# A change to a kernel

A Trainium2 kernel in Tile. Each change is traced through the code before it is run; then its result is given, and at the end why.

## The inputs

From the reference program:

~~~python
D_MODEL = 1024
BATCH = 1
SEQ = 1024
DEPTH = 1
HEAD_DIM = 64
N_FOX_HEADS = 8
N_SB_HEADS = 8
FOX_WIDTH = N_FOX_HEADS * HEAD_DIM
SB_WIDTH = N_SB_HEADS * HEAD_DIM
MIX_WIDTH = FOX_WIDTH + SB_WIDTH
IN_COLS = 3 * FOX_WIDTH + 3 * SB_WIDTH + N_FOX_HEADS
Q_BLOCK = 128
N_MEM = 256
N_MEM_HEADS = 4
MEM_HEAD_DIM = D_MODEL // N_MEM_HEADS
D_FF = ((8 * D_MODEL // 3 + 255) // 256) * 256
CONV_WIDTH = 3
EPS = 1e-6
kernel_name = "hybrid_fox_stickbreak_memxattn_convffn"
_drawn_inputs = setup_inputs
def setup_inputs(seed: int = 0) -> dict:
    key = jax.random.key(seed)
    ks = jax.random.split(key, 24)
    f32 = jnp.float32
    def nrm(k, shape, fan_in):
        return jax.random.normal(k, shape, f32) * (fan_in ** -0.5)
    def gain(k, shape):
        return 1.0 + 0.02 * jax.random.normal(k, shape, f32)
    return {
        "x": jax.random.normal(ks[0], (BATCH, SEQ, D_MODEL), f32),
        "mem": jax.random.normal(ks[1], (BATCH, N_MEM, D_MODEL), f32),
        "attn_norm_g": gain(ks[2], (DEPTH, D_MODEL)),
        "w_in": nrm(ks[3], (DEPTH, D_MODEL, IN_COLS), D_MODEL),
        "b_forget": jnp.linspace(1.0, 6.0, N_FOX_HEADS, dtype=f32)[None, :]
                    + 0.1 * jax.random.normal(ks[4], (DEPTH, N_FOX_HEADS), f32),
        "fox_out_g": gain(ks[5], (DEPTH, FOX_WIDTH)),
        "sb_out_g": gain(ks[6], (DEPTH, SB_WIDTH)),
        "w_out": nrm(ks[7], (DEPTH, MIX_WIDTH, D_MODEL), MIX_WIDTH),
        "xattn_norm_g": gain(ks[8], (DEPTH, D_MODEL)),
        "mem_norm_g": gain(ks[9], (DEPTH, D_MODEL)),
        "w_mq": nrm(ks[10], (DEPTH, D_MODEL, D_MODEL), D_MODEL),
        "w_mkv": nrm(ks[11], (DEPTH, D_MODEL, 2 * D_MODEL), D_MODEL),
        "w_mo": nrm(ks[12], (DEPTH, D_MODEL, D_MODEL), D_MODEL),
        "ffn_norm_g": gain(ks[13], (DEPTH, D_MODEL)),
        "w_up": nrm(ks[14], (DEPTH, D_MODEL, 2 * D_FF), D_MODEL),
        "conv_w": nrm(ks[15], (DEPTH, CONV_WIDTH, 2 * D_FF), CONV_WIDTH),
        "conv_b": 0.02 * jax.random.normal(ks[16], (DEPTH, 2 * D_FF), f32),
        "w_down": nrm(ks[17], (DEPTH, D_FF, D_MODEL), D_FF),
        "final_norm_g": gain(ks[18], (D_MODEL,)),
    }
def setup_inputs(seed=0):
    import zlib
    import numpy as np
    out = dict(_drawn_inputs(seed))
    spreads = {}
    factors = {'attn_norm_g': 2.669,
     'fox_out_g': 5.226,
     'sb_out_g': 5.088,
     'xattn_norm_g': 8.0,
     'mem_norm_g': 8.0,
     'ffn_norm_g': 4.772,
     'conv_b': 4.984,
     'final_norm_g': 2.903}
    for name, (base, spread) in spreads.items():
        noise = np.random.default_rng([zlib.crc32(name.encode()), seed]).standard_normal(out[name].shape)
        drawn = base * np.exp(spread * noise) if base else spread * noise
        out[name] = __import__('jax').numpy.asarray(drawn.astype(out[name].dtype))
    for name, factor in factors.items():
        out[name] = (out[name] * factor).astype(out[name].dtype)
    return out
~~~

## The kernel

This version passes the check below.

~~~python
from contextlib import ExitStack
import concourse.bass as bass
import concourse.tile as tile
from concourse import mybir
from concourse._compat import with_exitstack
from concourse.masks import make_identity
F32 = mybir.dt.float32
F32R = mybir.dt.float32r
BF16 = mybir.dt.bfloat16
AF = mybir.ActivationFunctionType
ALU = mybir.AluOpType
AX = mybir.AxisListType
PSUM = bass.MemoryType.PSUM
DRAM = bass.MemoryType.DRAM
P = 128
D = 1024
KC = D // P
S = 1024
TB = S // P
NMEM = 256
FF = 2816
NFB = FF // P
HD = 64
STAGE = 99
NEG = -1.0e30
EPS = 1.0e-6
KINDS = ("s", "f")
C_ATTN = 0
C_OUTG = 8
C_XATTN = 16
C_MEM = 24
C_FFN = 32
C_CW = 40
C_CB = C_CW + 3 * 2 * NFB
NPCOL = C_CB + 2 * NFB
@with_exitstack
def hybrid_block(ctx, tc, x, mem, w, wf, pcol, bfg, fing, out):
    nc = tc.nc
    V, A, G, T = nc.vector, nc.scalar, nc.gpsimd, nc.tensor
    const = ctx.enter_context(tc.tile_pool(name="const", bufs=1))
    small = ctx.enter_context(tc.tile_pool(name="small", bufs=4))
    dram = ctx.enter_context(tc.tile_pool(name="dram", bufs=1, space=DRAM))
    x1_d = dram.tile([S, D], F32, name="x1_d")
    x2_d = dram.tile([S, D], F32, name="x2_d")
    a_d = [dram.tile([P, S], F32, name=f"a_d{n}") for n in range(NFB)]
    mT_d = dram.tile([P, 4096], F32R, name="mT_d")
    mix_d = [[dram.tile([P, S], F32R, name=f"mix_d{a}_{kc}") for kc in range(KC)] for a in range(2)]
    negc_d = dram.tile([8, S], F32, name="negc_d")
    ident = const.tile([P, P], F32, name="ident")
    make_identity(nc, ident)
    identb = const.tile([P, P], BF16, name="identb")
    V.tensor_copy(identb, ident)
    mask_f = const.tile([P, P], BF16, name="mask_f")
    mask_s = const.tile([P, P], BF16, name="mask_s")
    ones = const.tile([P, 1], F32, name="ones")
    V.memset(ones, 1.0)
    mhalf = const.tile([P, 8], F32, name="mhalf")
    V.memset(mhalf, -0.5)
    pc = const.tile([P, NPCOL], F32, name="pc")
    bf = const.tile([8, 1], F32, name="bf")
    wfh = const.tile([P, KC, 8], F32R, name="wfh")
    wfl = const.tile([P, KC, 8], F32R, name="wfl")
    def col(c):
        return pc[:, c:c + 1]
    A.preload_act_table_set("natural_log_exp_and_others")
    def rsqrt_mean(dst, ss, n, cnt):
        V.tensor_scalar(out=dst[:, :n], in0=ss[:, :n], scalar1=1.0 / cnt, scalar2=EPS,
                        op0=ALU.mult, op1=ALU.add)
        G.tensor_tensor(dst[:, :n], dst[:, :n], mhalf[:, :n], op=ALU.pow)
    def make_w(rp, wp):
        def get(i):
            hi = wp.tile([P, 1024], F32R, tag="whi", name=f"whi{i}")
            lo = wp.tile([P, 1024], F32R, tag="wlo", name=f"wlo{i}")
            for c in (slice(0, 512), slice(512, 1024)):
                raw = rp.tile([P, 512], F32, tag="wraw", name=f"wraw{i}", bufs=3)
                nc.sync.dma_start(raw, w[i, :, c])
                G.tensor_scalar(out=hi[:, c], in0=raw, scalar1=1.0, scalar2=0.0, op0=ALU.mult, op1=ALU.add)
                V.tensor_tensor(lo[:, c], raw, hi[:, c].bitcast(F32), op=ALU.subtract)
            return hi, lo
        return get
    def mm3(o, lt, rt, start, stop):
        T.matmul(o, lt[0], rt[0], start=start, stop=False)
        T.matmul(o, lt[0], rt[1], start=False, stop=False)
        T.matmul(o, lt[1], rt[0], start=False, stop=stop)
    def split(hi, lo, ps, scale):
        if isinstance(scale, float):
            A.activation(hi, ps, AF.Copy, scale=scale)
        else:
            A.activation(hi, ps, AF.Identity, scale=scale)
        V.scalar_tensor_tensor(out=lo, in0=ps, scalar=scale, in1=hi.bitcast(F32),
                               op0=ALU.mult, op1=ALU.subtract)
    def norm_half(src_tiles, gcol, hi, lo, pst, wk, n=4, tags=(("T", 2),), xtag="xn"):
        ss = small.tile([P, 4], F32, tag="ss", name="ss")
        rs = small.tile([P, 4], F32, tag="rs", name="rs")
        xn = []
        for j in range(n):
            xs = src_tiles[j]
            t = wk.tile([P, D], F32, tag=xtag, name="xn")
            A.activation(t, xs, AF.Square, accum_out=ss[:, j:j + 1])
            rsqrt_mean(rs[:, j:j + 1], ss[:, j:j + 1], 1, D)
            V.tensor_scalar(out=t, in0=xs, scalar1=rs[:, j:j + 1], scalar2=None, op0=ALU.mult)
            xn.append(t)
        for kc in range(KC):
            tg, nb = tags[kc % len(tags)]
            pt = pst.tile([P, 512], F32, tag=tg, name="ptn", bufs=nb)
            for j in range(n):
                T.transpose(pt[:, j * P:(j + 1) * P], xn[j][:, kc * P:(kc + 1) * P], ident)
            split(hi[kc], lo[kc], pt[:, :n * P], col(gcol + kc))
    ti = 0
    wp = ctx.enter_context(tc.tile_pool(name="wp", bufs=2, reuse_waits="tile"))
    getw = make_w(wp, wp)
    slot_pool = {}
    ta = ctx.enter_context(tc.tile_pool(name="ta", bufs=1, reuse_waits="tile"))
    tb_ = ctx.enter_context(tc.tile_pool(name="tb", bufs=1, side="right", reuse_waits="tile"))
    sqp = ctx.enter_context(tc.tile_pool(name="sqp", bufs=1, reuse_waits="tile"))
    slot_pool.update({0: ta, 3: ta, 1: tb_, 2: tb_})
    def slot(k, nm, kc=KC):
        t = slot_pool[k].tile([P, 4096], F32R, tag=f"t{k}", name=nm)
        return t.rearrange("p (k c) -> p k c", k=kc)
    qkp = {"s": ctx.enter_context(tc.tile_pool(name="qks", bufs=2, reuse_waits="tile"))}
    vp = ctx.enter_context(tc.tile_pool(name="vp", bufs=3, reuse_waits="tile"))
    def slot_list(k, nm, kc=KC):
        t = slot(k, nm, kc)
        return [t[:, i, :] for i in range(kc)]
    def half(k, l, nm):
        return slot_list(k, nm + "h"), slot_list(l, nm + "l")
    def eight(nm, n):
        t = [qkp["s"].tile([P, 1024], F32R, tag=g, name=f"{nm}_{g}{i}", bufs=b)
             for g, b, i in (("q", 2, 0), ("q", 2, 1), ("k1", 2, 0), ("k1", 2, 1), ("k2", 1, 0))]
        v5 = vp.tile([P, 2, 1024], F32R, tag="v", name=nm + "_v0")
        v7 = vp.tile([P, 2, 1024], F32R, tag="v", name=nm + "_v1")
        t += [v5[:, 0, :], v5[:, 1, :], v7[:, 0, :]]
        w_ = 4096 // n
        t = [x_[:, c:c + w_] for x_ in t for c in range(0, 1024, w_)]
        return t[:n], t[n:]
    att = ExitStack()
    ps = att.enter_context(tc.tile_pool(name="ps", bufs=2, space=PSUM, reuse_waits="tile"))
    hT = [half(0, 1, "h1_0"), half(2, 3, "h1_1")]
    with tc.tile_pool(name="nx", bufs=4, side="right", reuse_waits="tile") as nx:
        for th in range(2):
            xt = []
            for j in range(4):
                t = nx.tile([P, D], F32, tag="xin", name="xin")
                nc.sync.dma_start(t, x[(4 * th + j) * P:(4 * th + j + 1) * P, :])
                xt.append(t)
            if th == 0:
                nc.scalar.dma_start(pc, pcol)
                nc.scalar.dma_start(bf, bfg)
            norm_half(xt, C_ATTN, hT[th][0], hT[th][1], ps, nx, tags=(("T", 2), ("S", 3)))
        xt = []
        for j in range(2):
            t = nx.tile([P, D], F32, tag="xin", name="mrow")
            nc.sync.dma_start(t, mem[j * P:(j + 1) * P, :])
            xt.append(t)
        mT_ = nx.tile([P, KC, 512], F32R, name="mT0", bufs=1)
        norm_half(xt, C_MEM, *[[mT_[:, kc, a * NMEM:(a + 1) * NMEM] for kc in range(KC)] for a in range(2)], ps, nx, n=2, tags=(("T", 2), ("S", 3)))
        nc.sync.dma_start(mT_d.bitcast(F32), mT_.rearrange("p k c -> p (k c)").bitcast(F32))
        zb = nx.tile([P, P], F32, name="zb", bufs=1)
        V.memset(zb, 0.0)
        G.affine_select(out=mask_f, in_=zb, compare_op=ALU.is_ge, fill=NEG, base=0,
                        pattern=[[-1, P]], channel_multiplier=1)
        G.affine_select(out=mask_s, in_=zb, compare_op=ALU.is_ge, fill=NEG, base=-1,
                        pattern=[[-1, P]], channel_multiplier=1)
        wfr = nx.tile([P, KC, 8], F32, name="wfr", bufs=1)
        nc.scalar.dma_start(wfr, wf)
        A.activation(wfh, wfr, AF.Copy)
        V.tensor_tensor(wfl, wfr, wfh.bitcast(F32), op=ALU.subtract)
    qkp["f"] = att.enter_context(tc.tile_pool(name="qkf", bufs=2, reuse_waits="tile"))
    pp = att.enter_context(tc.tile_pool(name="pp", bufs=1, reuse_waits="tile"))
    sw = att.enter_context(tc.tile_pool(name="sw", bufs=2, reuse_waits="tile"))
    def forget():
        fz = sw.tile([8, S], F32, tag="aw", name="fz")
        fe = sw.tile([8, S], F32, tag="aw", name="fe")
        fc = pp.tile([8, S], F32, tag="p7", name="fc")
        for th in range(2):
            pf = ps.tile([P, 512], F32, tag="P", name="pf")
            for kc in range(KC):
                mm3(pf[:8, :], (wfh[:, kc, :], wfl[:, kc, :]),
                    (hT[th][0][kc], hT[th][1][kc]), kc == 0, kc == KC - 1)
            A.activation(fz[:, th * 512:(th + 1) * 512], pf[:8, :], AF.Identity, bias=bf)
        A.activation(fe, fz, AF.Abs)
        A.activation(fe, fe, AF.Exp, scale=-1.0)
        A.activation(fe, fe, AF.Ln, bias=1.0)
        V.tensor_scalar(out=fz, in0=fz, scalar1=-1.0, scalar2=0.0, op0=ALU.mult, op1=ALU.max)
        V.tensor_tensor_scan(out=fc, data0=fz, data1=fe, initial=0.0, op0=ALU.add, op1=ALU.add)
        nc.sync.dma_start(negc_d, fc)
    def load_v(pr):
        nonlocal ti
        w2 = [getw(ti), getw(ti + 1)]
        ti += 2
        vt = [vp.tile([P, TB, 2, 2 * HD], F32R, tag="v", name=f"v{pr}{a}") for a in range(2)]
        for tb in range(TB):
            pv = ps.tile([P, 512], F32, tag="P", name="pv")
            th, o = tb // 4, (tb % 4) * P
            for kc in range(KC):
                wv = [t.rearrange("p (k c) -> p k c", k=4)[:, kc % 4, :] for t in w2[kc // 4]]
                mm3(pv[:, :256], (hT[th][0][kc][:, o:o + P], hT[th][1][kc][:, o:o + P]),
                    wv, kc == 0, kc == KC - 1)
            p4 = pv[:, :256].rearrange("p (h d) -> p h d", h=4)
            for a in range(2):
                A.activation(vt[a][:, tb, :, :HD], p4[:, 2 * a:2 * a + 2, :], AF.Copy)
                V.tensor_tensor(vt[a][:, tb, :, HD:], p4[:, 2 * a:2 * a + 2, :],
                                vt[a][:, tb, :, :HD].bitcast(F32), op=ALU.subtract)
        return vt
    def load_qk(kind, pr):
        nonlocal ti
        qk, nm = qkp[kind], f"{kind}{pr}"
        qt = [qk.tile([P, S], F32R, tag="q", name=f"q{nm}{a}") for a in range(2)]
        k1 = [qk.tile([P, S], F32R, tag="k1", name=f"k1{nm}{a}") for a in range(2)]
        k2 = qk.tile([P, S], F32R, tag="k2", name=f"k2{nm}", bufs=1)
        r = [slice(0, HD), slice(HD, P)]
        for which in range(2):
            wt = [t.rearrange("p (k c) -> p k c", k=KC) for t in getw(ti)]
            ti += 1
            for th in range(2):
                pq = ps.tile([P, 512], F32, tag="P", name="pq")
                for kc in range(KC):
                    mm3(pq, (wt[0][:, kc, :], wt[1][:, kc, :]),
                        (hT[th][0][kc], hT[th][1][kc]), kc == 0, kc == KC - 1)
                c = slice(th * 512, (th + 1) * 512)
                for a in range(2):
                    if which == 0:
                        split(qt[a][r[a], c], qt[a][r[1 - a], c], pq[r[a], :], 0.125)
                    else:
                        A.activation(k1[a][r[a], c], pq[r[a], :], AF.Copy)
                        V.tensor_tensor(k2[r[a], c], pq[r[a], :], k1[a][r[a], c].bitcast(F32),
                                        op=ALU.subtract)
        for a in range(2):
            nc.scalar.dma_start(k1[a][r[1 - a], :].bitcast(F32), k1[a][r[a], :].bitcast(F32))
        return qt, k1, k2
    def scores(kind, i, a, q, k1, k2):
        w_ = P * (i + 1)
        outp = []
        for c0 in range(0, w_, 512):
            n = min(512, w_ - c0)
            st = ps.tile([P, 512], F32, tag="S", name="st", bufs=3)
            diag = c0 + n == w_
            r_ = slice(a * HD, (a + 1) * HD)
            lq = q[:, i * P:(i + 1) * P]
            T.matmul(st[:, :n], lq, k1[:, c0:c0 + n], start=True, stop=False)
            T.matmul(st[:, :n], lq[r_, :], k2[r_, c0:c0 + n], start=False, stop=not diag)
            if diag:
                T.matmul(st[:, n - P:n], identb, mask_f if kind == "f" else mask_s,
                         start=False, stop=True)
            outp.append((st, c0, n))
        return outp
    def fox_row(i, sts, p, negc):
        w_ = P * (i + 1)
        mx = small.tile([P, 2], F32, tag="mx", name="mx")
        for st, c0, n in sts:
            V.tensor_tensor_reduce(out=p[:, c0:c0 + n], in0=st[:, :n], in1=negc[:, c0:c0 + n],
                                   scale=1.0, scalar=-3.0e38, op0=ALU.add, op1=ALU.max,
                                   accum_out=mx[:, c0 // 512:c0 // 512 + 1])
        nm = small.tile([P, 1], F32, tag="nm", name="nm")
        V.tensor_scalar(out=nm, in0=mx[:, 0:1], scalar1=mx[:, 1:2] if len(sts) == 2 else -3.0e38,
                        scalar2=-1.0, op0=ALU.max, op1=ALU.mult)
        rsum = small.tile([P, 1], F32, tag="rsum", name="rsum")
        A.activation(p[:, :w_], p[:, :w_], AF.Exp, bias=nm, accum_out=rsum)
        V.reciprocal(rsum, rsum)
        G.tensor_scalar(out=p[:, :w_], in0=p[:, :w_], scalar1=rsum, scalar2=0.0,
                        op0=ALU.mult, op1=ALU.add)
    def sb_row(i, sts, p):
        w_ = P * (i + 1)
        p = p[:, :w_]
        a = sw.tile([P, S], F32, tag="aw", name="aw")[:, :w_]
        for st, c0, n in sts:
            A.activation(a[:, c0:c0 + n], st[:, :n], AF.Sigmoid, scale=-1.0)
            A.activation(p[:, c0:c0 + n], st[:, :n], AF.Sigmoid)
        V.tensor_tensor_scan(out=a[:, ::-1], data0=a[:, ::-1], data1=a[:, ::-1],
                             initial=1.0, op0=ALU.mult, op1=ALU.min)
        G.tensor_tensor(p[:, :w_ - 1], p[:, :w_ - 1], a[:, 1:], op=ALU.mult)
    def attend(kind, h, a, vt, hq, qkt, ost):
        q, k1, k2 = qkt[0][a], qkt[1][a], qkt[2]
        if kind == "f":
            negc = sw.tile([P, S], F32, tag="negc", name="negc", bufs=2)
            nc.sync.dma_start(negc, negc_d[h:h + 1, :].broadcast_to([P, S]))
        for g in range(2):
            rows = []
            for i in range(4 * g, 4 * g + 4):
                sts = scores(kind, i, a, q, k1, k2)
                p = pp.tile([P, P * (i + 1)], F32, tag=f"p{i}", name=f"p{i}")
                if kind == "f":
                    fox_row(i, sts, p, negc)
                else:
                    sb_row(i, sts, p)
                rows.append(p)
            po = ps.tile([P, 512], F32, tag="O", name="po", bufs=1)
            nkb = 4 * g + 4
            for kb in range(nkb):
                j0 = max(0, kb - 4 * g)
                pt = ps.tile([P, 512], F32, tag="T", name="pt")
                for j in range(j0, 4):
                    T.transpose(pt[:, j * P:(j + 1) * P], rows[j][:, kb * P:(kb + 1) * P], ident)
                th_ = sw.tile([P, 512], F32R, tag="pth", name="pth")
                tl_ = sw.tile([P, 512], F32R, tag="ptl", name="ptl")
                c = slice(j0 * P, 512)
                A.activation(th_[:, c], pt[:, c], AF.Copy)
                V.tensor_tensor(tl_[:, c], pt[:, c], th_[:, c].bitcast(F32), op=ALU.subtract)
                T.matmul(po[:, c], vt[:, kb, hq, :], th_[:, c], start=kb == 0, stop=False)
                T.matmul(po[:, c], vt[:, kb, hq, :], tl_[:, c], start=False, stop=kb == nkb - 1)
            o = ost[g][a * HD:(a + 1) * HD, :]
            A.activation(o, po[HD:, :], AF.Copy)
            V.tensor_tensor(o, po[:HD, :], o, op=ALU.add)
    rsg = [const.tile([P, TB], F32, name=f"rsg{s}") for s in range(2)]
    def token_rms(s, g, tag):
        pss = ps.tile([P, 512], F32, tag=tag, name="pss", bufs=1 if tag == "O" else 2)
        for j in range(4):
            tb = 4 * g + j
            T.matmul(pss[:, 2 * j:2 * j + 1], sqacc["fs"[s]][:, tb * P:(tb + 1) * P], ones,
                     start=True, stop=True)
        r = rsg[s][:, 4 * g:4 * g + 4]
        V.tensor_copy(r, pss[:, 0:8:2])
        rsqrt_mean(r, r, 4, 512)
    def load_mixed(s, m, n):
        for kc in range(n):
            for a in range(2):
                nc.sync.dma_start(m[a][kc].bitcast(F32), mix_d[a][4 * s + kc].bitcast(F32))
        return m
    sqacc = {"s": sw.tile([P, S], F32, name="sqaccs", bufs=1), "f": sqp.tile([P, S], F32, tag="sq", name="sqaccf")}
    for pr in range(4):
        vt = load_v(pr)
        for ki, kind in enumerate(KINDS):
            qkt = load_qk(kind, pr)
            if pr == 0 and ki == 0:
                forget()
            if pr == 3 and ki == 1:
                mixF = load_mixed(0, eight("mxf", 4), 3)
            ost = [sw.tile([P, 512], F32, tag="ost", name="ost") for _ in range(2)]
            for a in range(2):
                attend(kind, 2 * pr + a, a, vt[ki], a, qkt, ost)
            kc = pr + (0 if kind == "f" else 4)
            for g in range(2):
                c = slice(g * 512, (g + 1) * 512)
                o = ost[g]
                if pr == 3 and ki == 1:
                    split(mixF[0][3][:, c], mixF[1][3][:, c], o, col(C_OUTG + kc))
                else:
                    mh = sw.tile([P, 512], F32R, tag="pth", name="mh")
                    ml = sw.tile([P, 512], F32R, tag="ptl", name="ml")
                    split(mh, ml, o, col(C_OUTG + kc))
                    nc.sync.dma_start(mix_d[0][kc][:, c].bitcast(F32), mh.bitcast(F32))
                    nc.sync.dma_start(mix_d[1][kc][:, c].bitcast(F32), ml.bitcast(F32))
                acc = sqacc[kind][:, c]
                if pr == 0:
                    A.activation(acc, o, AF.Square)
                else:
                    A.activation(o, o, AF.Square)
                    (G if pr < 3 else V).tensor_tensor(acc, acc, o, op=ALU.add)
            if pr == 3 and ki == 0:
                for g in range(2):
                    token_rms(1, g, "O")
    mk_ = slot(1, "mk")
    mv_ = slot(2, "mv", 4)
    mk = [mk_[:, :, a * NMEM:(a + 1) * NMEM] for a in range(2)]
    mv = [mv_[:, 2 * a:2 * a + 2, :] for a in range(2)]
    mT_ = slot(0, "mT")
    mT = [[mT_[:, kc, a * NMEM:(a + 1) * NMEM] for kc in range(KC)] for a in range(2)]
    nc.sync.dma_start(mT_.rearrange("p k c -> p (k c)").bitcast(F32), mT_d.bitcast(F32))
    for c in range(KC):
        wt = [t.rearrange("p (k c) -> p k c", k=KC) for t in getw(ti)]
        ti += 1
        pk = ps.tile([P, 512], F32, tag="P", name="pk")
        for kc in range(KC):
            mm3(pk[:, :NMEM], (wt[0][:, kc, :], wt[1][:, kc, :]), (mT[0][kc], mT[1][kc]),
                kc == 0, kc == KC - 1)
        split(mk[0][:, c, :], mk[1][:, c, :], pk[:, :NMEM], 1.0)
    for nh in range(2):
        pv = [ps.tile([P, 512], F32, tag="P", name="pmv") for _ in range(2)]
        for k2 in range(4):
            wt = [t.rearrange("p (k c) -> p k c", k=2) for t in getw(ti)]
            ti += 1
            for kk in range(2):
                kc = 2 * k2 + kk
                for mb in range(2):
                    mm3(pv[mb], (mT[0][kc][:, mb * P:(mb + 1) * P], mT[1][kc][:, mb * P:(mb + 1) * P]),
                        (wt[0][:, kk, :], wt[1][:, kk, :]), kc == 0, kc == KC - 1)
        for mb in range(2):
            split(mv[0][:, mb, nh * 512:(nh + 1) * 512], mv[1][:, mb, nh * 512:(nh + 1) * 512], pv[mb], 1.0)
    def mixed_out(m, nh, evac):
        nonlocal ti
        wt2 = [[t.rearrange("p (k c) -> p k c", k=2) for t in getw(ti + a)] for a in range(2)]
        ti += 2
        for tb in range(TB):
            pm = ps.tile([P, 512], F32, tag="P", name="pm")
            for kc in range(4):
                wt = wt2[kc // 2]
                mm3(pm, (m[0][kc][:, tb * P:(tb + 1) * P], m[1][kc][:, tb * P:(tb + 1) * P]),
                    (wt[0][:, kc % 2, :], wt[1][:, kc % 2, :]), kc == 0, kc == 3)
            evac(tb, slice(nh * 512, (nh + 1) * 512), pm)
    xs = None
    def evac_s(tb, nsl, pm):
        nonlocal xs
        rows = slice((tb - tb % 2) * P, (tb - tb % 2 + 2) * P)
        if tb % 2 == 0:
            xs = sw.tile([P, D], F32, tag="aw", name="xs").rearrange("p (b c) -> p b c", b=2)
            nc.sync.dma_start(xs, x[rows, nsl].rearrange("(b p) c -> p b c", p=P))
        V.scalar_tensor_tensor(out=xs[:, tb % 2, :], in0=pm, scalar=rsg[1][:, tb:tb + 1], in1=xs[:, tb % 2, :],
                               op0=ALU.mult, op1=ALU.add)
        if tb % 2 == 1:
            nc.sync.dma_start(x1_d[rows, nsl].rearrange("(b p) c -> p b c", p=P), xs)
    mixS = load_mixed(1, (slot_list(3, "mxsh", 4), slot_list(0, "mxsl", 4)), 4)
    for nh in range(2):
        mixed_out(mixS, nh, evac_s)
    att.close()
    x1p = ctx.enter_context(tc.tile_pool(name="x1p", bufs=1, reuse_waits="tile"))
    xr = [x1p.tile([P, D], F32, tag=f"xr{tb}", name=f"xr{tb}") for tb in range(TB)]
    mid = ExitStack()
    wk = mid.enter_context(tc.tile_pool(name="wk", bufs=4, reuse_waits="tile"))
    ps = mid.enter_context(tc.tile_pool(name="ps2", bufs=3, space=PSUM, reuse_waits="tile"))
    wrk = mid.enter_context(tc.tile_pool(name="wrk", bufs=1, reuse_waits="tile"))
    waiting = []
    def evac_f(tb, nsl, pm):
        if nsl.start == 0:
            nc.sync.dma_start(xr[tb], x1_d[tb * P:(tb + 1) * P, :])
            if tb == 1:
                for g in range(2):
                    token_rms(0, g, "T")
            waiting.append((tb, pm))
            if tb == 0:
                return
            for t, p_ in waiting:
                V.scalar_tensor_tensor(out=xr[t][:, nsl], in0=p_, scalar=rsg[0][:, t:t + 1], in1=xr[t][:, nsl],
                                       op0=ALU.mult, op1=ALU.add)
            waiting.clear()
            return
        V.scalar_tensor_tensor(out=xr[tb][:, nsl], in0=pm, scalar=rsg[0][:, tb:tb + 1], in1=xr[tb][:, nsl],
                               op0=ALU.mult, op1=ALU.add)
    for nh in range(2):
        mixed_out(mixF, nh, evac_f)
    if STAGE == 1:
        for tb in range(TB):
            nc.sync.dma_start(out[tb * P:(tb + 1) * P, :], xr[tb])
        mid.close()
        return
    h2 = [half(3, 0, "h2_0"), eight("h2_1", 8)]
    for th in range(2):
        norm_half(xr[4 * th:4 * th + 4], C_XATTN, h2[th][0], h2[th][1], ps, wk)
    ti0 = ti
    qmp = mid.enter_context(tc.tile_pool(name="qmp", bufs=2, reuse_waits="tile"))
    for th in range(2):
        ti = ti0
        probs = []
        for h in range(4):
            qm = [qmp.tile([P, 2, 512], F32R, tag=f"qm{a}", name=f"qm{a}") for a in range(2)]
            for cc in range(2):
                wt = [t.rearrange("p (k c) -> p k c", k=KC) for t in getw(ti)]
                ti += 1
                pq = ps.tile([P, 512], F32, tag="P", name="pqm", bufs=3)
                for kc in range(KC):
                    mm3(pq, (wt[0][:, kc, :], wt[1][:, kc, :]), (h2[th][0][kc], h2[th][1][kc]),
                        kc == 0, kc == KC - 1)
                split(qm[0][:, cc, :], qm[1][:, cc, :], pq, 0.0625)
            p = wk.tile([P, D], F32, tag="xn", name="pm").rearrange("p (j m) -> p j m", j=4)
            nm = small.tile([P, 4], F32, tag="nmm", name="nmm")
            rsum = small.tile([P, 4], F32, tag="rsm", name="rsm")
            for jp in range(2):
                st = ps.tile([P, 512], F32, tag="S", name="stm", bufs=3)
                st = st.rearrange("p (j m) -> p j m", j=2)
                for jj in range(2):
                    o = (2 * jp + jj) * P
                    for cc in range(2):
                        mm3(st[:, jj, :], (qm[0][:, cc, o:o + P], qm[1][:, cc, o:o + P]),
                            (mk[0][:, 2 * h + cc, :], mk[1][:, 2 * h + cc, :]), cc == 0, cc == 1)
                V.tensor_reduce(out=nm[:, 2 * jp:2 * jp + 2], in_=st, axis=AX.X, op=ALU.max, negate=True)
                for jj in range(2):
                    j = 2 * jp + jj
                    A.activation(p[:, j, :], st[:, jj, :], AF.Exp, bias=nm[:, j:j + 1],
                                 accum_out=rsum[:, j:j + 1])
            V.reciprocal(rsum, rsum)
            for j in range(4):
                G.tensor_scalar(out=p[:, j, :], in0=p[:, j, :], scalar1=rsum[:, j:j + 1], scalar2=0.0,
                                op0=ALU.mult, op1=ALU.add)
            probs.append(p)
        om = half(3, 0, "om0") if th == 0 else eight("om1", 8)
        for h in range(4):
            pth, ptl = [], []
            for mb in range(2):
                pt = ps.tile([P, 512], F32, tag="T", name="ptm", bufs=2)
                for j in range(4):
                    T.transpose(pt[:, j * P:(j + 1) * P],
                                probs[h][:, j, mb * P:(mb + 1) * P], ident)
                if mb == 0:
                    t = sqp.tile([P, 1024], F32R, tag="sq", name="ptm0")
                    a_, b_ = t[:, :512], t[:, 512:]
                else:
                    a_ = wrk.tile([P, 512], F32R, tag="pth1", name="pthm")
                    b_ = wrk.tile([P, 512], F32R, tag="ptl1", name="ptlm")
                split(a_, b_, pt, 1.0)
                pth.append(a_)
                ptl.append(b_)
            for cc in range(2):
                c = 2 * h + cc
                po = ps.tile([P, 512], F32, tag="P", name="pom", bufs=3)
                for mb in range(2):
                    mm3(po, (mv[0][:, mb, c * P:(c + 1) * P], mv[1][:, mb, c * P:(c + 1) * P]),
                        (pth[mb], ptl[mb]), mb == 0, mb == 1)
                split(om[0][c], om[1][c], po, 1.0)
        for nh in range(2):
            nsl = slice(nh * 512, (nh + 1) * 512)
            for s in range(2):
                wt2 = [[t.rearrange("p (k c) -> p k c", k=2) for t in getw(ti + a)] for a in range(2)]
                ti += 2
                for j in range(4):
                    tb = 4 * th + j
                    pm = ps.tile([P, 512], F32, tag="S", name="pmo", bufs=3)
                    for c4 in range(4):
                        kc = 4 * s + c4
                        wt = wt2[c4 // 2]
                        mm3(pm, (om[0][kc][:, j * P:(j + 1) * P], om[1][kc][:, j * P:(j + 1) * P]),
                            (wt[0][:, c4 % 2, :], wt[1][:, c4 % 2, :]), c4 == 0, c4 == 3)
                    V.tensor_tensor(xr[tb][:, nsl], pm, xr[tb][:, nsl], op=ALU.add)
    if STAGE == 2:
        for tb in range(TB):
            nc.sync.dma_start(out[tb * P:(tb + 1) * P, :], xr[tb])
        mid.close()
        return
    def views(t, n):
        return [t[:, i * 512:(i + 1) * 512] for i in range(n)]
    def retile(k, nm, dt=F32):
        return x1p.tile([P, D], dt, tag=f"xr{k}", name=nm)
    b11 = views(slot(3, "b11").rearrange("p k c -> p (k c)"), 8)
    b21 = views(slot(0, "b21").rearrange("p k c -> p (k c)"), 8)
    def ffn_norm(th):
        ss = small.tile([P, 4], F32, tag="ss", name="ss")
        rs = small.tile([P, 4], F32, tag="rs", name="rs")
        xn = []
        for j in range(4):
            xs = xr[4 * th + j]
            t = wk.tile([P, D], F32, tag="xn", name="xn")
            A.activation(t, xs, AF.Square, accum_out=ss[:, j:j + 1])
            rsqrt_mean(rs[:, j:j + 1], ss[:, j:j + 1], 1, D)
            V.tensor_scalar(out=t, in0=xs, scalar1=rs[:, j:j + 1], scalar2=None, op0=ALU.mult)
            xn.append(t)
        return xn
    def tr(xn, kc):
        pt = ps.tile([P, 512], F32, tag="T", name="ptn", bufs=2)
        for j in range(4):
            T.transpose(pt[:, j * P:(j + 1) * P], xn[j][:, kc * P:(kc + 1) * P], ident)
        return pt
    def spill_x2(tb):
        nc.sync.dma_start(x2_d[tb * P:(tb + 1) * P, :], xr[tb])
    for tb in range(4):
        spill_x2(tb)
    xn = ffn_norm(0)
    f1 = [retile(k, f"f1{k}") for k in range(4)]
    f1 = sum([views(t, 2) for t in f1], [])
    for kc in range(KC):
        pt = tr(xn, kc)
        b, k = (b11, b21)[kc // 4], kc % 4
        A.activation(f1[kc], pt, AF.Identity, scale=col(C_FFN + kc))
        split(b[k], b[4 + k], pt, col(C_FFN + kc))
    def pairs(t):
        return (t[:, :512], t[:, 512:])
    ops = [{}, {}]
    s1s = slot(1, "ops").rearrange("p k c -> p (k c)")
    for e in range(2):
        ops[e]["a11"] = pairs(wp.tile([P, 1024], F32R, tag="whi", name=f"a11{e}"))
        ops[e]["a12"] = pairs(wp.tile([P, 1024], F32R, tag="wlo", name=f"a12{e}"))
    for i, o in enumerate(("s1", "s2", "s3", "a22")):
        ops[0][o] = pairs(s1s[:, i * 1024:(i + 1) * 1024])
    tmp = [wp.tile([P, 512], F32, tag="wraw", name=f"tmp{i}", bufs=3) for i in range(3)]
    raw0 = views(sqp.tile([P, 1024], F32, tag="sq", name="raw_g"), 2)
    raw0 += [wrk.tile([P, 512], F32, tag=g, name="raw_" + g) for g in ("pth1", "ptl1")]
    up0 = ti
    def split_op(dst, src, eng):
        if eng is A:
            A.activation(dst[0], src, AF.Copy)
        else:
            G.tensor_scalar(out=dst[0], in0=src, scalar1=1.0, scalar2=0.0, op0=ALU.mult, op1=ALU.add)
        V.tensor_tensor(dst[1], src, dst[0].bitcast(F32), op=ALU.subtract)
    raws = {}
    def load_gate(n):
        i = up0 + 2 * n
        if n < 2:
            g = raw0[:2] if n == 0 else tmp[:2]
            for k in range(2):
                nc.sync.dma_start(g[k], w[i, :, k * 512:(k + 1) * 512])
        else:
            t = retile((2 * n) % 3, f"wg{n}")
            nc.sync.dma_start(t, w[i])
            g = views(t, 2)
        raws[n] = g
    def load_val(n):
        i = up0 + 2 * n + 1
        if n == 0:
            v = raw0[2:]
            for k in range(2):
                nc.sync.dma_start(v[k], w[i, :, k * 512:(k + 1) * 512])
        else:
            t = retile((2 * n + 1) % 3, f"wv{n}")
            nc.sync.dma_start(t, w[i])
            v = views(t, 2)
        raws[n] = raws[n] + v
    def prep_gate(n):
        o = ops[n % 2]
        split_op(o["a11"], raws[n][0], G)
        split_op(o["a12"], raws[n][1], G)
    def prep_sums(n):
        o = ops[n % 2]
        r11, r12, r21, r22 = raws[n]
        m1, m2 = (tmp[2], tmp[2]) if n < 2 else tmp[:2]
        G.tensor_tensor(m1, r21, r22, op=ALU.add)
        split_op(o["s1"], m1, A)
        G.tensor_tensor(m2, m1, r11, op=ALU.subtract)
        split_op(o["s2"], m2, A)
        G.tensor_tensor(r21, r21, r11, op=ALU.subtract)
        split_op(o["s3"], r21, A)
        G.tensor_tensor(r12, r12, m2, op=ALU.subtract)
        if n > 0:
            split_op(o["s4"], r12, A)
    def prep_a22(n):
        split_op(ops[n % 2]["a22"], raws[n][3], G)
    banks = {}
    def part(n, k, op, bt, tag, kc):
        if kc == 0:
            banks[k] = ps.tile([P, 512], F32, tag=tag, name="up_" + k, bufs=2 if tag == "T" else 3)
        a = [t.rearrange("p (k c) -> p k c", k=4) for t in ops[n % 2][op]]
        mm3(banks[k], (a[0][:, kc, :], a[1][:, kc, :]), (bt[kc], bt[4 + kc]), kc == 0, kc == 3)
    def product(n, k, op, bt, tag):
        for kc in range(4):
            part(n, k, op, bt, tag, kc)
    xn = ffn_norm(1)
    load_gate(0)
    load_val(0)
    load_gate(1)
    prep_gate(0)
    prep_sums(0)
    prep_a22(0)
    early = []
    pt0 = (tr(xn, 0), tr(xn, 4))
    for n in range(2):
        if n == 1:
            prep_gate(1)
        product(n, "p1", "a11", b11, "P")
        product(n, "p2", "a12", b21, "S")
        early.append((banks["p1"], banks["p2"]))
    for tb in range(4, TB):
        spill_x2(tb)
    cg = retile(7, "cg")
    lo_, hi_ = slice(0, 512), slice(512, 1024)
    def first_sum():
        A.activation(cg[:, hi_], banks["p1"], AF.Copy)
        V.tensor_tensor(cg[:, lo_], banks["p2"], cg[:, hi_], op=ALU.add)
    banks["p1"], banks["p2"] = early[0]
    first_sum()
    t1 = views(slot(2, "t1").rearrange("p k c -> p (k c)"), 8)
    t2 = sum([views(qmp.tile([P, 2, 512], F32R, tag=f"qm{a}", name=f"t2{a}{i}").rearrange("p k c -> p (k c)"), 2)
              for a in range(2) for i in range(2)], [])
    rest = [qkp["s"].tile([P, 1024], F32R, tag=g, name=f"bt_{g}", bufs=b) for g, b in
            (("q", 2), ("q", 2), ("k1", 2), ("k1", 2), ("k2", 1))]
    rest = sum([views(t, 2) for t in rest], [])
    for i in range(3):
        rest += views(vp.tile([P, 2, 1024], F32R, tag="v", name=f"bt_v{i}").rearrange("p k c -> p (k c)"), 4)
    b22, t3, t4 = rest[:8], rest[8:16], rest[16:19] + [None] + rest[19:] + [None]
    tm = [views(retile(4 + i, f"tm{i}"), 2) for i in range(3)]
    for k in range(4):
        g1, g2 = col(C_FFN + k), col(C_FFN + 4 + k)
        f12, f22, w2 = [t[k % 2] for t in tm]
        p12, p22 = pt0 if k == 0 else (tr(xn, k), tr(xn, 4 + k))
        if k == 3:
            ops[0]["s4"] = pairs(wk.tile([P, 1024], F32R, tag="xn", name="s40"))
            split_op(ops[0]["s4"], raws[0][1], A)
        A.activation(f12, p12, AF.Identity, scale=g1)
        A.activation(f22, p22, AF.Identity, scale=g2)
        V.tensor_tensor(f1[k], f12, f1[k], op=ALU.subtract)
        V.tensor_tensor(w2, f22, f1[k], op=ALU.subtract)
        V.tensor_tensor(f12, f12, f22, op=ALU.subtract)
        A.activation(t1[k], f1[k], AF.Copy)
        V.tensor_tensor(t1[4 + k], f1[k], t1[k].bitcast(F32), op=ALU.subtract)
        A.activation(b22[k], f22, AF.Copy)
        V.tensor_tensor(b22[4 + k], f22, b22[k].bitcast(F32), op=ALU.subtract)
        A.activation(t2[k], w2, AF.Copy)
        V.tensor_tensor(t2[4 + k], w2, t2[k].bitcast(F32), op=ALU.subtract)
        A.activation(t3[k], f12, AF.Copy)
        G.tensor_tensor(t3[4 + k], f12, t3[k].bitcast(F32), op=ALU.subtract)
        G.tensor_tensor(w2, f1[4 + k], w2, op=ALU.subtract)
        if k == 3:
            e_ = retile(3, "t4x", F32R)
            t4[3], t4[7] = views(e_, 2)
        A.activation(t4[k], w2, AF.Copy)
        G.tensor_tensor(t4[4 + k], w2, t4[k].bitcast(F32), op=ALU.subtract)
        for o, op, bt, tag in (("p5", "s1", t1, "P"), ("p6", "s2", t2, "S"), ("p7", "s3", t3, "P")):
            part(0, o, op, bt, tag, k)
        if k > 0:
            part(0, "p4", "a22", t4, "S", k - 1)
    product(0, "p3", "s4", b22, "T")
    part(0, "p4", "a22", t4, "S", 3)
    for o, e in (("a22", 1), ("s1", 1), ("s2", 1)):
        ops[e][o] = pairs(wk.tile([P, 1024], F32R, tag="xn", name=o + str(e)))
    ops[1]["s3"] = pairs(sqp.tile([P, 1024], F32R, tag="sq", name="s31"))
    ops[1]["s4"] = tuple(wrk.tile([P, 512], F32R, tag=g, name="s4" + g) for g in ("pth1", "ptl1"))
    load_val(1)
    load_gate(2)
    cv, yg, yv = [retile(4 + i, nm) for i, nm in enumerate(("cv", "yg", "yv"))]
    def conv(y, c, cb):
        A.activation(y, c, AF.Identity, scale=col(C_CW + 2 * 2 * NFB + cb), bias=col(C_CB + cb))
        V.scalar_tensor_tensor(out=y[:, 1:], in0=c[:, :1023], scalar=col(C_CW + 2 * NFB + cb),
                               in1=y[:, 1:], op0=ALU.mult, op1=ALU.add)
        V.scalar_tensor_tensor(out=y[:, 2:], in0=c[:, :1022], scalar=col(C_CW + cb),
                               in1=y[:, 2:], op0=ALU.mult, op1=ALU.add)
    for n in range(NFB):
        if n + 1 < NFB:
            prep_sums(n + 1)
            prep_a22(n + 1)
        if n + 2 < NFB:
            load_val(n + 2)
        if n + 3 < NFB:
            load_gate(n + 3)
        if n < 2:
            banks["p1"], banks["p2"] = early[n]
        else:
            product(n, "p1", "a11", b11, "P")
            product(n, "p2", "a12", b21, "S")
        if n > 0:
            first_sum()
            product(n, "p6", "s2", t2, "P")
        V.tensor_tensor(cg[:, hi_], banks["p6"], cg[:, hi_], op=ALU.add)
        if n > 0:
            product(n, "p7", "s3", t3, "S")
        V.tensor_tensor(cv[:, hi_], banks["p7"], cg[:, hi_], op=ALU.add)
        if n > 0:
            product(n, "p5", "s1", t1, "T")
        V.tensor_tensor(cg[:, hi_], banks["p5"], cg[:, hi_], op=ALU.add)
        if n > 0:
            product(n, "p4", "a22", t4, "P")
        V.tensor_tensor(cv[:, lo_], banks["p4"], cv[:, hi_], op=ALU.add)
        V.tensor_tensor(cv[:, hi_], banks["p5"], cv[:, hi_], op=ALU.add)
        if n > 0:
            product(n, "p3", "s4", b22, "S")
        V.tensor_tensor(cg[:, hi_], banks["p3"], cg[:, hi_], op=ALU.add)
        conv(yg, cg, n)
        conv(yv, cv, NFB + n)
        A.activation(yg, yg, AF.Silu)
        V.tensor_tensor(yv, yg, yv, op=ALU.mult)
        nc.sync.dma_start(a_d[n], yv)
        if n + 2 < NFB:
            prep_gate(n + 2)
    ti = up0 + 2 * NFB
    def final_norm(tb, t, gb):
        ss = small.tile([P, 4], F32, tag="ss", name="ssf")
        rs = small.tile([P, 4], F32, tag="rs", name="rsf")
        A.activation(t, xr[tb], AF.Square, accum_out=ss[:, 0:1])
        rsqrt_mean(rs, ss, 1, D)
        V.scalar_tensor_tensor(out=t, in0=xr[tb], scalar=rs[:, 0:1], in1=gb, op0=ALU.mult, op1=ALU.mult)
        nc.sync.dma_start(out[tb * P:(tb + 1) * P, :], t)
    NG = NFB // 2
    pd_tags = ("T", "T", "S", "P", "S", "P", "S", "P")
    npd = 0
    xr = [None] * TB
    for g in range(NG):
        last = g == NG - 1
        at = slot((3, 0)[g % 2], f"act{g}").rearrange("p k c -> p (k c)")
        wt = slot(1 + g % 2, f"wd{g}").rearrange("p k c -> p (k c)")
        act, wts = [], []
        for c in range(2):
            n = 2 * g + c
            ah, al = at[:, 2 * c * D:(2 * c + 1) * D], at[:, (2 * c + 1) * D:(2 * c + 2) * D]
            a_ = wp.tile([P, D], F32, tag=("whi", "wlo")[c], name=f"a{n}")
            nc.sync.dma_start(a_, a_d[n])
            A.activation(ah, a_, AF.Copy)
            V.tensor_tensor(al, a_, ah.bitcast(F32), op=ALU.subtract)
            act.append((ah, al))
            wh, wl = wt[:, 2 * c * D:(2 * c + 1) * D], wt[:, (2 * c + 1) * D:(2 * c + 2) * D]
            for cs in (slice(0, 512), slice(512, 1024)):
                raw = wp.tile([P, 512], F32, tag="wraw", name=f"wraw{ti}", bufs=3)
                nc.sync.dma_start(raw, w[ti, :, cs])
                G.tensor_scalar(out=wh[:, cs], in0=raw, scalar1=1.0, scalar2=0.0, op0=ALU.mult, op1=ALU.add)
                V.tensor_tensor(wl[:, cs], raw, wh[:, cs].bitcast(F32), op=ALU.subtract)
            ti += 1
            wts.append((wh, wl))
        if last:
            fin = [qmp.tile([P, 2, 512], F32, tag=f"qm{a}", name=f"fin{a}{i}").rearrange("p k c -> p (k c)")
                   for a in range(2) for i in range(2)]
            nc.sync.dma_start(fin[0], fing.broadcast_to([P, D]))
        for tb in range(TB):
            if g == 0:
                xr[tb] = retile(tb, f"x2{tb}")
                nc.sync.dma_start(xr[tb], x2_d[tb * P:(tb + 1) * P, :])
            for nh in range(2):
                nsl = slice(nh * 512, (nh + 1) * 512)
                tag = pd_tags[npd % 8]
                npd += 1
                pd = ps.tile([P, 512], F32, tag=tag, name="pd", bufs=2 if tag == "T" else 3)
                for c in range(2):
                    mm3(pd, (act[c][0][:, tb * P:(tb + 1) * P], act[c][1][:, tb * P:(tb + 1) * P]),
                        (wts[c][0][:, nsl], wts[c][1][:, nsl]), c == 0, c == 1)
                V.tensor_tensor(xr[tb][:, nsl], pd, xr[tb][:, nsl], op=ALU.add)
            if last:
                final_norm(tb, fin[1 + tb % 3], fin[0])
    mid.close()
def arrange(inputs):
    import numpy as np
    def lhs(m):
        return m.reshape(-1, P, m.shape[1]).transpose(1, 0, 2).reshape(P, -1)
    def blocks(m, k, c):
        return [lhs(m[i * k * P:(i + 1) * k * P]) for i in range(m.shape[0] // (k * P))]
    w_in = inputs["w_in"][0]
    off = {"f": 0, "s": 1536}
    ch = []
    for pr in range(4):
        cs = [off[k] + pr * P for k in KINDS]
        ch += blocks(np.concatenate([w_in[:, c + 1024:c + 1024 + P] for c in cs], 1), 4, 256)
        for c in cs:
            ch.append(lhs(w_in[:, c:c + P]))
            ch.append(lhs(w_in[:, c + 512:c + 512 + P]))
    def w_out(s):
        m = inputs["w_out"][0][s * 512:(s + 1) * 512]
        return sum([blocks(m[:, nh * 512:(nh + 1) * 512], 2, 512) for nh in range(2)], [])
    kv = inputs["w_mkv"][0]
    ch += [lhs(kv[:, c * P:(c + 1) * P]) for c in range(KC)]
    for nh in range(2):
        ch += blocks(kv[:, D + nh * 512:D + (nh + 1) * 512], 2, 512)
    ch += w_out(1) + w_out(0)
    ch += [lhs(inputs["w_mq"][0][:, c * P:(c + 1) * P]) for c in range(KC)]
    for nh in range(2):
        ch += blocks(inputs["w_mo"][0][:, nh * 512:(nh + 1) * 512], 2, 512)
    up, down = inputs["w_up"][0], inputs["w_down"][0]
    for c in range(NFB):
        ch.append(lhs(up[:, c * P:(c + 1) * P]))
        ch.append(lhs(up[:, FF + c * P:FF + (c + 1) * P]))
    ch += blocks(down, 1, D)
    cols = [inputs["attn_norm_g"][0], inputs["fox_out_g"][0], inputs["sb_out_g"][0],
            inputs["xattn_norm_g"][0], inputs["mem_norm_g"][0], inputs["ffn_norm_g"][0],
            inputs["conv_w"][0].reshape(-1), inputs["conv_b"][0]]
    return {
        "x": inputs["x"][0],
        "mem": inputs["mem"][0],
        "w": np.stack(ch),
        "wf": lhs(w_in[:, 3072:3080]).reshape(P, KC, 8),
        "pcol": np.concatenate(cols).reshape(-1, P).T,
        "bfg": inputs["b_forget"][0].reshape(8, 1),
        "fing": inputs["final_norm_g"].reshape(1, D),
    }
def kernel(**inputs):
    import numpy as _np
    import concourse.bacc as _bacc
    import concourse.tile as _tile
    from concourse import mybir as _mybir
    from concourse.bass_utils import run_bass_kernel_spmd as _run
    laid = arrange({k: _np.asarray(v) for k, v in inputs.items()})
    nc = _bacc.Bacc("TRN2", target_bir_lowering=False, num_devices=1)
    arrays, args = {}, []
    for name, a in laid.items():
        a = _np.ascontiguousarray(a)
        arrays[f"in_{name}_dram"] = a
        args.append(nc.dram_tensor(f"in_{name}_dram", a.shape, _mybir.dt.from_np(a.dtype), kind="ExternalInput").ap())
    args.append(nc.dram_tensor("out_0_dram", (S, D), _mybir.dt.float32, kind="ExternalOutput").ap())
    with _tile.TileContext(nc) as tc:
        hybrid_block(tc, *args)
    r = _run(nc, [arrays], core_ids=[0])
    return r.results[0]["out_0_dram"].reshape(1, S, D)
~~~

## The check

Each version is built for the chip and then run in the instruction-level simulator with its race detector on. The run must end, and the outputs must be finite and agree with the reference within bounds. A version can fail by a data race, a semaphore race, a deadlock, NaN or inf, wrong values, a read of memory that it has not written, or a refusal by the build. The simulator fills memory that was never written with NaN and refuses most reads of bytes that still belong to an earlier tile. Tile gives a tile its slot at its first write; tiles of one tag take their slots in the order in which the code first writes them, while other ready work may be reordered; a deadlock over slots is found when the kernel is built.

## Change 1, to the kernel above

~~~diff
--- before.py
+++ after.py
@@ -135,6 +135,7 @@
         return t[:n], t[n:]
     att = ExitStack()
     ps = att.enter_context(tc.tile_pool(name="ps", bufs=2, space=PSUM, reuse_waits="tile"))
+    ps_att = ps
     hT = [half(0, 1, "h1_0"), half(2, 3, "h1_1")]
     with tc.tile_pool(name="nx", bufs=4, side="right", reuse_waits="tile") as nx:
         for th in range(2):
@@ -173,7 +174,7 @@
         fe = sw.tile([8, S], F32, tag="aw", name="fe")
         fc = pp.tile([8, S], F32, tag="p7", name="fc")
         for th in range(2):
-            pf = ps.tile([P, 512], F32, tag="P", name="pf")
+            pf = ps.tile([P, 512], F32, tag="P", name="pf", bufs=1)
             for kc in range(KC):
                 mm3(pf[:8, :], (wfh[:, kc, :], wfl[:, kc, :]),
                     (hT[th][0][kc], hT[th][1][kc]), kc == 0, kc == KC - 1)
@@ -190,7 +191,7 @@
         ti += 2
         vt = [vp.tile([P, TB, 2, 2 * HD], F32R, tag="v", name=f"v{pr}{a}") for a in range(2)]
         for tb in range(TB):
-            pv = ps.tile([P, 512], F32, tag="P", name="pv")
+            pv = ps.tile([P, 512], F32, tag="P", name="pv", bufs=1)
             th, o = tb // 4, (tb % 4) * P
             for kc in range(KC):
                 wv = [t.rearrange("p (k c) -> p k c", k=4)[:, kc % 4, :] for t in w2[kc // 4]]
@@ -213,7 +214,7 @@
             wt = [t.rearrange("p (k c) -> p k c", k=KC) for t in getw(ti)]
             ti += 1
             for th in range(2):
-                pq = ps.tile([P, 512], F32, tag="P", name="pq")
+                pq = ps.tile([P, 512], F32, tag="P", name="pq", bufs=1)
                 for kc in range(KC):
                     mm3(pq, (wt[0][:, kc, :], wt[1][:, kc, :]),
                         (hT[th][0][kc], hT[th][1][kc]), kc == 0, kc == KC - 1)
@@ -284,11 +285,11 @@
                 else:
                     sb_row(i, sts, p)
                 rows.append(p)
-            po = ps.tile([P, 512], F32, tag="O", name="po", bufs=1)
+            po = ps.tile([P, 512], F32, tag="O", name="po", bufs=2)
             nkb = 4 * g + 4
             for kb in range(nkb):
                 j0 = max(0, kb - 4 * g)
-                pt = ps.tile([P, 512], F32, tag="T", name="pt")
+                pt = ps.tile([P, 512], F32, tag="T", name="pt", bufs=2)
                 for j in range(j0, 4):
                     T.transpose(pt[:, j * P:(j + 1) * P], rows[j][:, kb * P:(kb + 1) * P], ident)
                 th_ = sw.tile([P, 512], F32R, tag="pth", name="pth")
@@ -303,7 +304,7 @@
             V.tensor_tensor(o, po[:HD, :], o, op=ALU.add)
     rsg = [const.tile([P, TB], F32, name=f"rsg{s}") for s in range(2)]
     def token_rms(s, g, tag):
-        pss = ps.tile([P, 512], F32, tag=tag, name="pss", bufs=1 if tag == "O" else 2)
+        pss = ps.tile([P, 512], F32, tag=tag, name="pss", bufs=2 if tag == "O" else 2)
         for j in range(4):
             tb = 4 * g + j
             T.matmul(pss[:, 2 * j:2 * j + 1], sqacc["fs"[s]][:, tb * P:(tb + 1) * P], ones,
@@ -359,13 +360,13 @@
     for c in range(KC):
         wt = [t.rearrange("p (k c) -> p k c", k=KC) for t in getw(ti)]
         ti += 1
-        pk = ps.tile([P, 512], F32, tag="P", name="pk")
+        pk = ps.tile([P, 512], F32, tag="P", name="pk", bufs=1)
         for kc in range(KC):
             mm3(pk[:, :NMEM], (wt[0][:, kc, :], wt[1][:, kc, :]), (mT[0][kc], mT[1][kc]),
                 kc == 0, kc == KC - 1)
         split(mk[0][:, c, :], mk[1][:, c, :], pk[:, :NMEM], 1.0)
     for nh in range(2):
-        pv = [ps.tile([P, 512], F32, tag="P", name="pmv") for _ in range(2)]
+        pv = [ps.tile([P, 512], F32, tag="P", name="pmv", bufs=1) for _ in range(2)]
         for k2 in range(4):
             wt = [t.rearrange("p (k c) -> p k c", k=2) for t in getw(ti)]
             ti += 1
@@ -381,7 +382,7 @@
         wt2 = [[t.rearrange("p (k c) -> p k c", k=2) for t in getw(ti + a)] for a in range(2)]
         ti += 2
         for tb in range(TB):
-            pm = ps.tile([P, 512], F32, tag="P", name="pm")
+            pm = ps.tile([P, 512], F32, tag="P", name="pm", bufs=1 if ps is ps_att else 3)
             for kc in range(4):
                 wt = wt2[kc // 2]
                 mm3(pm, (m[0][kc][:, tb * P:(tb + 1) * P], m[1][kc][:, tb * P:(tb + 1) * P]),
~~~

### Trace

1. Diff, in order.
   - `ps_att = ps` names the attention PSUM pool object.
   - `forget`: `pf`, tag `P`, from the pool default of 2 to `bufs=1`.
   - `load_v`: `pv`, tag `P`, to 1.
   - `load_qk`: `pq`, tag `P`, to 1.
   - `attend`: `po`, tag `O`, from 1 to 2; `pt`, tag `T`, states the default 2.
   - `token_rms`: `pss`, 2 for every tag.
   - Memory keys: `pk`, tag `P`, to 1.
   - Memory values: the two `pmv` tiles, tag `P`, to 1.
   - `mixed_out`: `pm`, tag `P`, 1 in the attention pool, otherwise 3.

2. Bank count. Each `[P, 512]` F32 tile is 2 KiB per partition, one bank. Before, the attention pool held P 2 + S 3 + O 1 + T 2 = 8. After: P 1 + S 3 + O 2 + T 2 = 8. The Trainium skill's PSUM page gives 8 banks per partition, so the space fits exactly. All users of `P` in this pool (`pf`, `pv`, `pq`, `pk`, `pmv`, `pm`) now say 1, and all users of `O` (`po`, `pss`) say 2, so no tag has disagreeing counts. `norm_half` passes `("T", 2), ("S", 3)`, which also agrees.

3. The name `ps_att` and the second pool. `mixed_out` is a closure reading `ps`, and `ps` is later rebound to pool `ps2`, made with `bufs=3`. For the `evac_s` calls `ps is ps_att` holds, giving 1; for the `evac_f` calls it does not, giving 3, as the pool default gave before. `ps_att` is assigned before any call. In `ps2`, P 3 + S 3 + T 2 = 8, unchanged.

4. Does any `P` user hold two tiles at once? `forget`: for th=0, `pf` is written by 8 `mm3` groups and read by one `A.activation(fz[...], pf[:8, :], ...)`; th=1 takes the slot after that. The activation needs nothing from th=1. Closed: only lost overlap.

5. `load_v`: for tb=0, 24 matmuls, then two ACT reads and two DVE reads, then tb=1 takes the bank; tb=7 ends the same way. The reads write `vt`, whose two `v` slots were obtained independently of later `pv` tiles. The `w2` weights (two pairs, filling both `whi` slots) serve all eight tb, and no weight load sits between two tb trips. Each tile finishes without a later `P` tile.

6. `load_qk`: per `which`, one weight pair; th=0 is accumulated and read by `split` or by the activation and subtraction, then th=1. On `which=1`, th=0 the next weight pair goes into the other `whi`/`wlo` slot. Nothing in an earlier `pq` waits for a later one. Sequential, so a single bank suffices.

7. `attend`: `po` with two slots. For g=0, `po` accumulates over kb 0..3 and is read by the two lines writing `o`; g=1 may start in the second bank. `token_rms(1, g, "O")` takes the two in turn, each read by `V.tensor_copy(r, pss[:, 0:8:2])`. Every group's first matmul has `start=True` in its own bank. `pss` in `token_rms` has four single-matmul groups in one bank with disjoint columns, none accumulating later, so clearing bits loses no sum. More slots than before; no added wait.

8. `pk`: for c=0, 24 matmuls into `pk[:, :NMEM]`, then `split` reads it on ACT and DVE; c=1 takes the bank; c=7 likewise. The weights rotate through two slots per tag, each released after its own c. Closed by the `split` line inside the c loop.

9. `pmv` is different in shape: `pv = [ps.tile(... bufs=1) for _ in range(2)]` makes two tiles, and both are filled within the same k2/kk loop: `for mb in range(2): mm3(pv[mb], ...)`. They are read only after all k2 trips, by `split(..., pv[mb], 1.0)`.
   First trip, nh=0, k2=0, kk=0, kc=0: mb=0 writes `pv[0]` first, which takes the one `P` slot (after `pk` of c=7 is released). mb=1 is then the first write of `pv[1]`, same tag. It needs `pv[0]` released, meaning after `pv[0]`'s last reader, the `split` for mb=0. That split needs kc=7 of mb=0, issued in trip k2=3.

10. Can reordering rescue it? Could TensorE run all eight kc for mb=0 first, then release the bank, then run mb=1? Those mb=0 matmuls do not depend on `pv[1]`, so the question turns on their weights.
   `getw(ti)` is called once per k2, so four pairs are needed, k2=0..3, each in tags `whi` and `wlo` of pool `wp`, which has `bufs=2`. Both mb values read each pair.
   - k2=0 pair in slot 0, k2=1 pair in slot 1 (slots become free once the earlier `pk` trips finish).
   - mb=0 can go through kc=0..3 on these two.
   - The k2=2 pair's first write needs the k2=0 pair released, and that pair is still to be read by mb=1 at kc=0 and kc=1.
   - mb=1 at kc=0 needs the bank of `pv[0]`.
   - `pv[0]` needs kc=4..7, whose weights are the k2=2 and k2=3 pairs.

   The cycle closes: the k2=2 weight slot waits on `pv[1]`'s matmuls, those wait on `pv[0]`'s release, and that waits on matmuls using the k2=2 weights. No order of ready work breaks it.

11. Is there another slot or other opening? The tags `whi`/`wlo` carry no `bufs` override in `make_w`, so two stands. Pool `ps` has only one `P` slot, by step 2, and every `P` line states 1. Reverse order of the two `pmv` tiles is excluded, since tiles of one tag are first written in code order, and the roles are symmetric in any case. Before the change, with two banks, both mb tiles were resident and the k2=0 pair was released after kc=1.

12. Remaining place: `pm` in the `evac_s` calls. For tb=0 the bank is read by `V.scalar_tensor_tensor(out=xs[:, 0, :], in0=pm, ...)`, then tb=1 takes it. `xs` is fetched at even tb and does not depend on a later `pm`. `evac_f` does hold tile tb=0 in `waiting` until tb=1, but in `ps2` with three slots, so it is not starved.

13. Weighing. Banks, tag counts, the closure and the sequential `P` users close. The `pmv` pair needs two live accumulators on one slot, with the weight rotation shutting off the only reordering, so the block is certain on every schedule. It is a slot deadlock, which would be found while the kernel is built, before any numbers arise. The forecast is a deadlock at the memory-value projection, nh=0.

Verdict before the run: it deadlocks (chance of passing: 2 in 100).

### Result

The version deadlocked.

~~~text
DeadlockException: Deadlock detected!
Tile xs_7176 (needed by I-7177, InstDMACopy from kernel.py::397) is waiting for a slot of tag 'aw' of pool 'sw' (bufs=2); all of that tag's slots are held by xs_7114, xs_7145.
Tile mxsl_7072 (needed by I-7074, InstDMACopy from kernel.py::318) is waiting for a slot of tag 't0' of pool 'ta' (bufs=1); all of that tag's slots are held by mT_6585.
Tile whi34_6929 (needed by I-6933, InstTensorScalarPtr from kernel.py::77) is waiting for a slot of tag 'whi' of pool 'wp' (bufs=2); all of that tag's slots are held by whi32_6885, whi33_6907.
Tile pmv_6884 (needed by I-6898, InstMatmult from kernel.py::82) is waiting for a slot of tag 'P' of pool 'ps' (bufs=1); all of that tag's slots are held by pmv_6883.
Tile wraw35_6957 (needed by I-6958, InstDMACopy from kernel.py::76) is waiting for a slot of tag 'wraw' of pool 'wp' (bufs=3); all of that tag's slots are held by wraw34_6931, wraw34_6935, wraw35_6953.
If the tiles on a line above must be live at the same time, raise bufs= for their tag or give some of them another tag.
  line 849, in kernel: with _tile.TileContext(nc) as tc:
~~~

## Trying a fix

Steps 9 and 10 found this fault: `pmv_6884` waits for the single `P` slot held by `pmv_6883`, while `whi34_6929` waits on `whi32_6885` and `whi33_6907`. The pair needs two banks at once; tag `O`, idle after the last `po`, now has two.

~~~diff
--- before.py
+++ after.py
@@ -367,5 +367,5 @@
         split(mk[0][:, c, :], mk[1][:, c, :], pk[:, :NMEM], 1.0)
     for nh in range(2):
-        pv = [ps.tile([P, 512], F32, tag="P", name="pmv", bufs=1) for _ in range(2)]
+        pv = [ps.tile([P, 512], F32, tag="O", name="pmv", bufs=2) for _ in range(2)]
         for k2 in range(4):
             wt = [t.rearrange("p (k c) -> p k c", k=2) for t in getw(ti)]
~~~

Both `pmv` accumulators can now be live, so each weight pair is released within its `k2` trip. The count stays P 1 + S 3 + O 2 + T 2 = 8 banks, and every `O` user says 2. The pair must wait for the last `po` tiles, but their readers need neither a `P` bank nor a later weight. For nh=1 each slot follows its own `split`. The remaining risk is a hidden wait among the single-slot `P` users, which looks small. Chance of passing: 93 in 100.

The patched version passed the check.

The run confirms that the build finds slots for every tile and that the outputs pass; the patched version was not run on a chip. The patch removes the fault and keeps the count of every tag as the change set it; only the `pmv` pair moves from tag `P` to tag `O`. That pair now takes its slots after the last `po` tiles. Tag `T`, also with two slots, is another place by the code; no run tested it.

## Why change 1 failed

The rule comes from the message: tiles that must be live at the same time need as many slots of their tag, or another tag. Before the change the pool default `bufs=2` gave tag `P` one bank for each of the two `pmv` accumulators, so the loops over `k2`, `kk` and `mb` could fill both in code order.

On a chip. The build stops while the instructions are being ordered, so no program exists and nothing reaches a chip.

The trace in hindsight. The forecast was right, by the true cause. Steps 9 and 10 decided it, and both hold. The doubt in step 10, whether reordering could rescue the block, is settled by the deadlock message. The patched version, which alters only the tag and count of the `pmv` pair, passed; so the other `P` users run on one slot, as steps 4 to 6, 8 and 12 expected. The recount agrees: 1 + 3 + 2 + 2 = 8 banks after the change, and eight kc over four weight pairs at two kc each.

To carry over. When a change lowers the `bufs` of a tag, check every place that writes more tiles of that tag than the new count before the last read of the first of them, and whether the other tags feeding them have enough slots for the first tile to finish alone.
